# A change to a kernel

A Trainium2 kernel in raw Bass. Each change is traced through the code before it is run; then its result is given, and at the end why.

## The inputs

From the reference program:

~~~python
D_MODEL = 1024
BATCH = 1
SEQ = 128
DEPTH = 2
DEC_BATCH = 1
DEC_SEQ = 512
PAST_LEN = 128
GRID_W = 64
N_EVEN = (DEPTH + 1) // 2
N_ODD = DEPTH // 2
N_MOD = 6
RMS_EPS = 1e-6
ROPE_THETA = 10000.0
NEG_INF = -1e30
Q_BLOCK = 128
CONV_DIM = 512
CONV_W = 3
HEAD_DIM_B = 64
N_HEADS_B = 8
N_KV_B = 2
WINDOW = 128
BAND_BLOCK = 128
EVEN_IN = 3 * CONV_DIM + (N_HEADS_B + 2 * N_KV_B) * HEAD_DIM_B
EVEN_OUT = CONV_DIM + N_HEADS_B * HEAD_DIM_B
N_HEADS_C = 8
Q_LORA = 384
KV_LORA = 256
NOPE_C = 64
ROPE_C = 32
V_DIM_C = 64
MLA_SCALE = (NOPE_C + ROPE_C) ** -0.5
CHUNK = 128
N_GROUPS_D = 4
GROUP_DIM_D = 128
D_D = N_GROUPS_D * GROUP_DIM_D
ODD_IN = Q_LORA + KV_LORA + ROPE_C + 2 * D_D
ODD_OUT = N_HEADS_C * V_DIM_C + D_D
PEER_HEADS = 8
PEER_DK = 256
N_KEYS = 128
N_EXPERTS = N_KEYS * N_KEYS
PEER_TOPK = 16
PEER_BLOCK = 128
kernel_name = "hybrid_diffusion_prefix_step"
~~~

The reference program's inputs, by name, type and shape:

~~~text
x_prompt: float32 [1, 128, 1024]
x_sample: float32 [1, 512, 1024]
cache_attn_k: float32 [1, 1, 128, 2, 64]
cache_attn_v: float32 [1, 1, 128, 2, 64]
cache_mla_ckv: float32 [1, 1, 128, 256]
cache_mla_krope: float32 [1, 1, 128, 32]
c: float32 [1, 1024]
c_ctx: float32 [1024]
w_mod: float32 [2, 1024, 6144]
b_mod: float32 [2, 6144]
g_norm1: float32 [2, 1024]
g_norm2: float32 [2, 1024]
ev_w_in: float32 [1, 1024, 2304]
ev_conv_w: float32 [1, 3, 512]
ev_sink: float32 [1, 8]
ev_w_out: float32 [1, 1024, 1024]
od_w_in: float32 [1, 1024, 1696]
od_g_qnorm: float32 [1, 384]
od_w_uq: float32 [1, 384, 768]
od_g_kvnorm: float32 [1, 256]
od_w_ukv: float32 [1, 256, 1024]
od_g_sgu: float32 [1, 512]
od_w_spatial: float32 [1, 4, 128, 128]
od_b_spatial: float32 [1, 4, 128]
od_w_out: float32 [1, 1024, 1024]
peer_wq: float32 [2, 1024, 2048]
peer_subkeys: float32 [2, 8, 2, 128, 128]
peer_u: float32 [2, 16384, 1024]
peer_v: float32 [2, 16384, 1024]
g_final: float32 [1024]
~~~

## The kernel

This version passes the check below. Parts that the changes do not touch are left out, as marked.

~~~python
import concourse.bass as bass
from concourse import mybir
from contextlib import ExitStack
P = 128
D, KD = 1024, 8
NP_TOK, NL_TOK = 128, 512
T, NT = 640, 5
HALF = 320
NKEY, PICKS = 128, 128
NH = 8
EPS = 1e-6
SCALE_B, SCALE_C = 64.0 ** -0.5, 96.0 ** -0.5
SPLIT, FOUND = 8, 8
GROUP = 4
NEG = -1.0e30
def plan():
    chunks, products = [], []
    def add(layer, kind, n, made=1, size=1024, together=False):
        first = len(products)
        for i in range(n):
            if not together:
                first = len(products)
            if not together or i == n - 1:
                products.extend([(layer, kind, i, j, len(chunks)) for j in range(made)])
            chunks.append((layer, kind, i, size, first, first + made))
    add(0, "in", 18)
    add(0, "out", 8)
    add(0, "wq", 16)
    add(0, "u", 128)
    add(0, "v", 128, made=0)
    add(1, "dzv", 4, made=3, together=True)
    add(1, "in", 10)
    add(1, "ukv_v", 1, made=3)
    add(1, "head", 8, made=2, size=3 * 96 + 2 * 128)
    add(1, "out", 8)
    add(1, "wq", 16)
    add(1, "u", 128)
    add(1, "v", 128, made=0)
    return chunks, products
CHUNKS, PRODUCTS = plan()
def chunk_at(layer, kind):
    return next(n for n, c in enumerate(CHUNKS) if c[0] == layer and c[1] == kind)
def product_at(layer, kind):
    return next(n for n, c in enumerate(PRODUCTS) if c[0] == layer and c[1] == kind)
def build(nc, a):
# ... lines 46 to 48 left out
    with ctx:
# ... lines 50 to 53 left out
        def at(name, shape, off, dt=F):
            return nc.alloc_sbuf_tensor_at(name, shape, dt, offset=off)
        def sb(name, shape, dt=F):
# ... lines 57 to 61 left out
            off = end[0]
            end[0] += (size + 31) // 32 * 32
            return at(name, shape, off, dt)
        def sem(name):
            return ctx.enter_context(nc.semaphore(name))
        x = sb("x", [P, KD, T])
        act_at = end[0]
# ... lines 69 to 81 left out
        mod = sb("mod", [P, 2, 48, 2])
# ... lines 83 to 85 left out
        mod_v = sb("mod_v", [P, 3, 2])
# ... lines 87 to 99 left out
        work = end[0]
# ... lines 101 to 118 left out
        pt1 = at("pt1", [P, T], work + 51712)
        ws_t = at("ws_t", [P, 4, P], work)
        b_s = at("b_s", [1, 4, P], work + 2048)
        g_sgu = at("g_sgu", [P, 512], work + 4096)
        cq_hi = at("cq_hi", [P, 3, T], act_at, R)
        cq_lo = at("cq_lo", [P, 3, T], act_at + 7680, R)
        ckv_hi = at("ckv_hi", [P, 2, 768], act_at + 15360, R)
        ckv_lo = at("ckv_lo", [P, 2, 768], act_at + 21504, R)
        k_head = at("k_head", [96, 2, 768], act_at + 27648)
        q_head = at("q_head", [96, 2, T], act_at + 33792)
# ... lines 129 to 136 stand in the diff
        cand = at("cand", [P, NH, 16, 16], work + 40960)
        top_v = at("top_v", [P, 16, 16], work + 49152)
        top_i = at("top_i", [P, 16, 16], work + 50176, U32)
        top_f = at("top_f", [P, 16, 16], work + 51200)
        best = at("best", [P, NH, 16], work + 52224)
        place = at("place", [P, NH, 16], work + 52736, U32)
        part_i = at("part_i", [P, NH, 16], work + 53248, U32)
        part_f = at("part_f", [P, NH, 16], work + 53760)
        gates = [at(f"gates{i}", [P, NKEY, 32], work + 16384 * i) for i in range(2)]
# ... lines 146 to 150 left out
        p_his = at("p_his", [P, SPLIT, NL_TOK], act_at, R)
        p_los = at("p_los", [P, SPLIT, NL_TOK], act_at + 16384, R)
        found = at("found", [P, FOUND, D], work + 16384)
        total = at("total", [P, D], a_out_at)
        unread_v = at("unread_v", [P, D], tmp_at)
# ... lines 156 to 162 left out
        aux = [ctx.enter_context(nc.psum_tensor(f"aux{i}", [P, 2, 512], F)) for i in range(2)]
        const_in = sem("const_in")
        const1_in, cache_in, cache1_in = sem("const1_in"), sem("cache_in"), sem("cache1_in")
        raw_in = [sem(f"raw_in{i}") for i in range(SPLIT)]
        hi_done, lo_done, slot_ready = sem("hi_done"), sem("lo_done"), sem("slot_ready")
        made = sem("made")
        taken = [sem(f"taken{i}") for i in range(2)]
        mod_in = [sem(f"mod_in{i}") for i in range(8)]
        mod_b_in = [sem(f"mod_b_in{i}") for i in range(2)]
# ... lines 172 to 178 stand in the diff
        var_ready, rstd_ready = sem("var_ready"), sem("rstd_ready")
        h_ready, hi_ready, lo_ready = sem("h_ready"), sem("hi_ready"), sem("lo_ready")
        rope_done, rope_applied = sem("rope_done"), sem("rope_applied")
        s_done, s_read = sem("s_done"), sem("s_read")
        neg_ready, e_ready, p_ready = sem("neg_ready"), sem("e_ready"), sem("p_ready")
        pt_done, pt_ready, pv_done, pv_read = sem("pt_done"), sem("pt_ready"), sem("pv_done"), sem("pv_read")
        state_out = sem("state_out")
        mix_done, mix_read, vv_ready = sem("mix_done"), sem("mix_read"), sem("vv_ready")
        conv_ready, ss_ready, ss_inv, ss_root = sem("conv_ready"), sem("ss_ready"), sem("ss_inv"), sem("ss_root")
# ... lines 188 to 190 left out
        shifted, exp_done, picks_ready = sem("shifted"), sem("exp_done"), sem("picks_ready")
# ... lines 192 to 195 left out
        ag_in = [sem(f"ag_in{i}") for i in range(4)]
        p_made, p_hi, p_lo = sem("p_made"), sem("p_hi"), sem("p_lo")
        v_done, v_taken, v_sum = sem("v_done"), sem("v_taken"), sem("v_sum")
        hi_v, where_ready = sem("hi_v"), sem("where_ready")
        found_in = [sem(f"found_in{i}") for i in range(FOUND)]
        act_in = [sem(f"act_in{i}") for i in range(2)]
        part_ready, added, total_turned = sem("part_ready"), sem("added"), sem("total_turned")
        y_ready, y_out = sem("y_ready"), sem("y_out")
        block = ctx.enter_context(nc.Block())
# ... lines 205 to 210 stand in the diff
        BRIDGE = 1
        BUILT = 2
        OUT = {l: product_at(l, "out") for l in range(2)}
        WQ = {l: product_at(l, "wq") for l in range(2)}
        UM = {l: product_at(l, "u") for l in range(2)}
        IN = {l: product_at(l, "in") for l in range(2)}
        DZV = product_at(1, "dzv")
        UKV, HEAD = product_at(1, "ukv_v"), product_at(1, "head")
        UC = {l: chunk_at(l, "u") for l in range(2)}
        VC = {l: chunk_at(l, "v") for l in range(2)}
        PIECES = 2
        A_EARLY = EARLY * SPLIT // 2
        A_LATE = (NKEY - EARLY * SPLIT) // 4
        A_ALL = (A_EARLY + A_LATE, A_EARLY + A_LATE, A_LATE, A_LATE)
        BODIES = NKEY // SPLIT
# ... lines 226 to 245 left out
        def wait(eng, s, value):
            if not isinstance(value, int) or value > 0:
                eng.wait_ge(s, value)
        def has_taken(eng, m):
            eng.wait_ge(taken[m % 2], m // 2 + 1)
        def last_use(n):
# ... lines 252 to 254 left out
            return made, past
# ... lines 256 to 258 left out
        def landing(slot, size=1024):
            return w_in[:, slot, 0:size]
# ... lines 261 to 276 left out
        def _(sp):
            def load_chunk(n):
                if n >= SPLIT:
                    sp.wait_ge(*last_use(n - SPLIT))
                sp.dma_start(landing(n % SPLIT, CHUNKS[n][3]), source(n)).then_inc(raw_in[n % SPLIT], 16)
            for n in range(2):
                load_chunk(n)
            for n in range(BY_DVE):
                if n >= 5:
                    sp.wait_ge(mod_used, n - 4)
                sp.dma_start(w_mod[:, n % 5], a["w_mod"][0, n]).then_inc(mod_in[n % 5], 16)
                if n < FIRST_MOD - BY_DVE:
                    if n >= 3:
                        sp.wait_ge(mod_pe_used, n - 2)
                    sp.dma_start(w_mod[:, 5 + n % 3], a["w_mod0"][n]).then_inc(mod_in[5 + n % 3], 16)
            for l in range(2):
                tile = FIRST_MOD
                for n in range(0 if l else 1, len(CHUNKS)):
                    if CHUNKS[n][0] == l and CHUNKS[n][1] not in ("u", "v"):
                        if n >= 2:
                            load_chunk(n)
                        if l == 0:
                            for k in range(tile, tile + MOD_BESIDE.get(n, 0)):
                                if k >= FIRST_MOD + 2:
# ... lines 301 to 313 stand in the diff
                      .then_inc(raw_in[slot], 16)
                def load_ag(c, u):
                    if not (isinstance(c, int) and c < 4):
                        sp.wait_ge(p_lo, NKEY * l + c - 3)
                    for w, src in enumerate((a["act_s"], a["gate_s"])):
                        sp.dma_start(ag[:, u % 4, w], src[l, bass.ds(c, 1), :, P:T].rearrange("o p n -> (o p) n"))\
                          .then_inc(ag_in[u % 4], 16)
                for u in range(GROUP):
                    sp.wait_ge(*last_use(VC[l] + u - SPLIT))
                    load_values(u, u)
                for k in range(2):
                    sp.wait_ge(gates_out[k], 16 * PIECES * 2 * (NT - 1) * (l + 1))
                for s in range(2):
                    sp.wait_ge(a_st[s], 32 * (A_ALL[s] * l + SPLIT // 2))
                for u in range(GROUP):
                    load_ag(u, u)
                for u in range(GROUP, SPLIT):
                    sp.wait_ge(*last_use(VC[l] + u - SPLIT))
                    load_values(u, u)
# ... lines 333 to 340 stand in the diff
                    for u in range(SPLIT):
# ... lines 342 to 351 stand in the diff
            sp.wait_ge(y_out, 16 * KD)
            sp.wait_ge(state_out, 16 * 4)
        @block.gpsimd
        def _(pool):
            def low(l, n, slot, size):
                pool.wait_ge(hi_done, n + 1 - NKEY * l)
                pool.tensor_tensor(w_lo[:, slot, 0:size], landing(slot, size),
                                   w_hi[:, slot, 0:size].bitcast(F), ALU.subtract).then_inc(lo_done, 1)
            def split_chunk(n):
                slot, size = n % SPLIT, CHUNKS[n][3]
                pool.wait_ge(raw_in[slot], 16 * (n // SPLIT + 1))
                pool.tensor_copy(w_hi[:, slot, 0:size], landing(slot, size)).then_inc(hi_done, 1)
                low(CHUNKS[n][0], n, slot, size)
            def split_loop(l):
                first = UC[l]
                with pool.Fori(0, BODIES) as i:
                    for u in range(SPLIT):
                        n = first + u
                        pool.wait_ge(raw_in[n % SPLIT], 16 * (n // SPLIT + 1) + 16 * i)
                        pool.sem_inc(slot_ready, 1)
                        pool.tensor_copy(w_hi[:, n % SPLIT, :], landing(n % SPLIT)).then_inc(hi_done, 1)
                        low(l, n + SPLIT * i, n % SPLIT, 1024)
            rows_of_v = a["v"].rearrange("l c p n -> (l c p) n")
            def fetch_row(l, k):
                if PICKS * l + k >= FOUND:
                    pool.wait_ge(added, PICKS * l + k - FOUND + 1)
                pool.indirect_dma_start(found[:, k % FOUND, :], None, rows_of_v,
                                        bass.IndirectOffsetOnAxis(ap=where_i[:, 0, k:k + 1], axis=0))\
                    .then_inc(found_in[k % FOUND], 16)
            def fetch_act(l, k):
                pool.indirect_dma_start(pick_act[:, k:k + 1], None, act_p[l],
                                        bass.IndirectOffsetOnAxis(ap=where_i[:, 1, k:k + 1], axis=0))\
                    .then_inc(act_in[k // 4 % 2], 16)
            def values_of(l):
# ... lines 386 to 390 left out
                for c in range(NKEY):
# ... lines 392 to 396 left out
                    slot = (VC[l] + c) % SPLIT
                    pool.wait_ge(hi_v, NKEY * l + c + 1)
                    pool.tensor_tensor(w_lo[:, slot, :], landing(slot), w_hi[:, slot, :].bitcast(F),
# ... lines 400 to 410 left out
        def _(pe):
# ... lines 412 to 416 left out
            def linear_step(out, w, width, k, kt, hi, lo, n, off=0):
                wh = w_hi[:, w, off + k * width:off + (k + 1) * width]
                wl = w_lo[:, w, off + k * width:off + (k + 1) * width]
# ... lines 420 to 422 left out
            def linear(out, w, width, kt, hi, lo, n, off=0):
                for k in range(kt):
                    mm = linear_step(out, w, width, k, kt, hi, lo, n, off)
                return mm
            def by_feature(m, width=P, kt=KD, hi=a_hi, lo=a_lo, cols=HALF, off=0):
                bank, w = begin(m)
                for h in range(2):
                    mm = linear(bank[0:width, h, 0:cols], w, width, kt, hi, lo,
                                slice(h * cols, (h + 1) * cols), off)
                mm.then_inc(made, 1)
            def by_feature_pair(m, ready):
                pair = [begin(m), begin(m + 1)]
                for k in range(KD):
                    pe.wait_ge(lo_ready, ready + k + 1)
                    for bank, w in pair:
# ... lines 438 to 440 left out
                        if k == KD - 1:
                            mm.then_inc(made, 1)
            def by_token(m, tiles, width, kt=KD, hi=a_hi, lo=a_lo, weights=None, ready=None):
# ... lines 444 to 457 left out
                mm.then_inc(made, 1)
# ... lines 459 to 496 left out
            for k in range(KD):
                norm_sum(k)
                if k < FIRST_MOD - BY_DVE:
                    pe.wait_ge(mod_in[5 + k % 3], 16 * (k // 3 + 1))
                    for kt in range(KD):
                        mm = pe.matmul(aux[1][:, 0, 2 * k:2 * k + 2], w_mod[:, 5 + k % 3, kt * P:(kt + 1) * P],
# ... lines 503 to 521 left out
            def weigh(v):
# ... lines 523 to 527 left out
                for c, tile in enumerate(tiles):
# ... lines 529 to 569 left out
            def experts(l):
                def expert(m0, w, split_value, taken_value, beside=0, between=None):
# ... lines 572 to 574 left out
                    for h in range(2):
                        n = slice(h * HALF, (h + 1) * HALF)
                        for k in range(KD):
                            mm = linear_step(acc[m0 % 2][:, h, 0:HALF], w, P, k, KD, a_hi, a_lo, n)
                            if h == 1 and k == KD - 1:
                                mm.then_inc(made, 1)
                            if KD * h + k in spots:
                                between()
                with pe.Fori(0, EARLY) as i:
                    for u in range(SPLIT):
                        expert(UM[l] + u, (UC[l] + u) % SPLIT, UC[l] + u + 1 + SPLIT * i,
                               (UM[l] + u) // 2 + (SPLIT // 2) * i)
                for c in range(SPLIT * EARLY, SPLIT * EARLY + BRIDGE):
                    expert(UM[l] + c, (UC[l] + c) % SPLIT, UC[l] + c + 1, (UM[l] + c) // 2)
                pe.wait_ge(picks_ready, l + 1)
# ... lines 590 to 596 left out
                def gates_of_four(n, q):
                    wait(pe, gate_read, n - 3)
# ... lines 599 to 605 left out
                def late(i):
                    for k in range(2):
# ... lines 608 to 611 left out
                        for u in range(SPLIT):
                            c = SPLIT * (EARLY + k) + BRIDGE + u
                            expert(UM[l] + c, (UC[l] + c) % SPLIT, UC[l] + c + 1 + 2 * SPLIT * i,
                                   (UM[l] + c) // 2 + SPLIT * i, BUILT, next_four)
                late(0)
                with pe.Fori(1, NT - 1) as i:
                    late(i)
                for c in range(NKEY - SPLIT + BRIDGE, NKEY):
                    expert(UM[l] + c, (UC[l] + c) % SPLIT, UC[l] + c + 1, (UM[l] + c) // 2)
# ... lines 621 to 629 left out
                def values(i, first=False, past=SPLIT):
                    for u in range(past):
                        chunk_ready(i, u)
                        for dt in range(KD):
                            if first and u == 0 and dt == 0:
                                pe.wait_ge(gate_read, GROUPS * (l + 1))
                            if first and u == 0 and dt == 4:
                                for m in (UM[l] + NKEY - 2, UM[l] + NKEY - 1):
# ... lines 638 to 641 left out
                with pe.Fori(1, BODIES - 1) as i:
                    values(i)
                values(BODIES - 1, past=GROUP)
                for u in range(GROUP, SPLIT):
                    chunk_ready(BODIES - 1, u)
# ... lines 647 to 669 left out
            for i, tiles in enumerate(((0, 1), (2, 3), (4,))):
# ... lines 671 to 699 left out
            def head_product(h, which):
# ... lines 701 to 704 left out
                width, kt, hi, lo, cols, off = ((96, 3, cq_hi, cq_lo, HALF, 0),
# ... lines 706 to 708 left out
                for half in range(2):
                    mm = linear(acc[1][0:width, half, 0:cols], w, width, kt, hi, lo,
                                slice(half * cols, (half + 1) * cols), off)
                mm.then_inc(made, 1)
# ... lines 713 to 736 left out
            for v in range(NUNIT):
# ... lines 738 to 757 left out
                for c, tile in enumerate(tiles):
# ... lines 759 to 764 left out
        def _(act):
            act.dma_start(c_all[:], a["c_all"]).then_inc(c_in, 16)
# ... lines 767 to 774 left out
            act.activation(c_all[:], c_all[:], ACT.Silu).then_inc(silu_ready, 1)
# ... lines 776 to 791 left out
            def high(n):
                l, row = n // 2, (0, 3)[n % 2]
                for k in range(KD):
                    act.wait_ge(h_ready, KD * n + k + 1)
                    for c, cols in ((0, slice(0, P)), (1, slice(P, T))):
                        h = tmp[:, k % 2, cols]
                        act.activation(h, h, ACT.Identity, bias=mod[:, l, KD * row + k, c:c + 1],
                                       scale=gain[:, n, k, c:c + 1]).then_inc(modulated, 1)
                    act.wait_ge(modulated, 2 * (KD * n + k + 1))
                    act.activation(a_hi[:, k, :], tmp[:, k % 2, :], ACT.Copy).then_inc(hi_ready, 1)
            def take(m, out, in_, func=ACT.Copy):
                act.wait_ge(made, m + 1)
# ... lines 804 to 819 left out
            act.wait_ge(made, m + 1)
# ... lines 821 to 831 left out
            for u in range(NUNIT + 4):
# ... lines 833 to 846 left out
                if u < NUNIT:
# ... lines 848 to 850 left out
                    act.activation(s_sb[:, u % 4, 0:n], s_sb[:, u % 4, 0:n], ACT.Exp, bias=st[:, 1:2],
                                   accum_out=st[:, 2:3])
                    act.activation(st[:, 3:4], sink[:, hd:hd + 1], ACT.Exp, bias=st[:, 1:2]).then_inc(e_ready, 1)
                if u in MIXED_AT:
                    k = MIXED_AT.index(u)
                    if k == 0:
                        act.wait_ge(made, OUT[0])
                        act.wait_ge(conv_ready, 4)
                    act.activation(a_hi[:, k, :], y[:, k, :], ACT.Copy).then_inc(hi_ready, 1)
            def out_and_route(l):
# ... lines 861 to 866 left out
                act.wait_ge(made, OUT[l])
# ... lines 868 to 878 left out
            def experts(l):
                def activation(slot, m0, made_value, stores, taken_value, c):
                    out = a_out[:, slot, :] if slot < 2 else tmp[:, slot - 2, :]
                    act.wait_ge(made, made_value)
                    wait(act, a_st[slot], 32 * stores)
                    act.activation(halves(out), feature(m0), ACT.Gelu_apprx_tanh).then_inc(taken[m0 % 2], 1)
                    act.wait_ge(taken[m0 % 2], taken_value)
                    act.dma_start(a["act_s"][l, bass.ds(c, 1), :, P:T].rearrange("o p n -> (o p) n"), out[:, P:T])\
                       .then_inc(a_st[slot], 16)
                    act.dma_start(act_p_rows[l][bass.ds(c, 1)].rearrange("o p n -> (o p) n"), out[:, 0:P])\
                       .then_inc(a_st[slot], 16)
                def late_stores(c):
                    return A_ALL[c % 4] * l + (A_EARLY if c % 4 < 2 else 0) + (c - EARLY * SPLIT) // 4
                def early(i):
                    for u in range(SPLIT):
                        m0 = UM[l] + u
                        activation(u % 2, m0, m0 + 1 + SPLIT * i, A_ALL[u % 2] * l + u // 2 + 4 * i,
                                   m0 // 2 + 1 + 4 * i, SPLIT * i + u)
                early(0)
                with act.Fori(1, EARLY) as i:
                    early(i)
                act.wait_ge(shifted, l + 1)
                gate_in = picks[:, 2, :, :]
                act.activation(gate_in, gate_in, ACT.Exp).then_inc(exp_done, 1)
                for c in range(SPLIT * EARLY, SPLIT * EARLY + BRIDGE):
                    m0 = UM[l] + c
                    activation(c % 4, m0, m0 + 1, late_stores(c), m0 // 2 + 1, c)
                for n in range(12 * l, 12 * l + 12):
                    t, w = 1 + (n - 12 * l) // 3, n % 3
                    act.wait_ge(turned, n + 1)
                    act.activation(picks_t[:, w, t * P:(t + 1) * P], aux[(n % 4) // 2][:, n % 2, 0:P],
                                   ACT.Copy).then_inc(turned_read, 1)
                def store_gates(k, piece, first_token):
                    keys = slice(NKEY // PIECES * piece, NKEY // PIECES * (piece + 1))
                    act.dma_start(a["gate_s"][l, keys, :, bass.ds(first_token, 32)].rearrange("e p t -> p e t"),
                                  gates[k][:, keys, :]).then_inc(gates_out[k], 16)
                def late(i):
                    for k in range(2):
                        q = 0
                        for u in range(SPLIT):
                            c = SPLIT * (EARLY + k) + BRIDGE + u
                            m0 = UM[l] + c
                            activation(c % 4, m0, m0 + 1 + 16 * i, late_stores(c) + 4 * i,
                                       m0 // 2 + 1 + 8 * i, c + 16 * i)
                            for _ in range(BUILT):
# ... lines 924 to 926 left out
                                if qq == 0:
                                    wait(act, gates_out[half], 16 * PIECES * (2 * (NT - 1) * l + k + 2 * i))
# ... lines 929 to 937 left out
                with act.Fori(1, NT - 1) as i:
                    late(i)
                def high_v(i, u):
                    slot = (VC[l] + u) % SPLIT
                    act.wait_ge(raw_in[slot], 16 * ((VC[l] + u) // SPLIT + 1) + 16 * i)
                    act.activation(w_hi[:, slot, :], landing(slot), ACT.Copy).then_inc(hi_v, 1)
                def high_p(i, u):
                    n = NKEY * l + u + SPLIT * i
                    act.wait_ge(p_made, n + 1)
                    if isinstance(i, int) and i == 0:
                        act.wait_ge(made, UM[l] + NKEY)
# ... lines 949 to 951 left out
                for c in range(NKEY - SPLIT + BRIDGE, NKEY):
                    m0 = UM[l] + c
# ... lines 954 to 963 left out
                with act.Fori(1, BODIES) as i:
# ... lines 965 to 969 left out
            def x_complete(l):
                return lambda k: act.wait_ge(v_taken, 16 * l + ADDS.index(("prompt", k)) + 1)
# ... lines 972 to 982 left out
            for t in range(NT):
                if t:
                    act.wait_ge(ss_ready, t)
                act.activation(rstd[:, 0:512], vv[:, t, :], ACT.Square, accum_out=ss[:, t:t + 1])\
# ... lines 987 to 1033 left out
            def take_head(h, which):
                m = HEAD + 2 * h + which
                act.wait_ge(made, m + 1)
# ... lines 1037 to 1040 left out
            for u in range(NUNIT + 2):
# ... lines 1042 to 1053 left out
                if u < NUNIT:
# ... lines 1055 to 1059 left out
                    act.activation(p_sb[:, u % 2, 0:n], flat0[u % 2][:, 0:n], ACT.Exp, bias=st[:, 1:2],
                                   scale=SCALE_C, accum_out=st[:, 2:3]).then_inc(s_read, 1)
# ... lines 1062 to 1066 left out
        def _(dve):
            steps = [0]
            def note(ins):
                ins.then_inc(dve_step, 1)
# ... lines 1071 to 1073 left out
            def step(ins):
                note(ins)
                settle()
            norm = [0]
            def variance(tiles=KD):
                dve.wait_ge(sq_used, SQ[norm[0]] + tiles)
                step(dve.tensor_scalar(halves(rstd[:]), aux[0][:, :, 0:HALF], 1.0 / (P * tiles), EPS,
                                       ALU.mult, ALU.add))
# ... lines 1082 to 1084 left out
            def normed(s):
                for k in range(KD + 1):
                    if k < KD:
# ... lines 1088 to 1090 left out
                        dve.tensor_tensor(h, x[:, k, :], rstd[:], ALU.mult).then_inc(h_ready, 1)
# ... lines 1092 to 1095 left out
            def add_to_x(k, l, row, banks, free):
                parts = [(slice(0, P), banks[0][:, 0:P], 0), (slice(P, HALF), banks[0][:, P:HALF], 1),
                         (slice(HALF, T), banks[1][:, 0:HALF], 1)]
                for i, (cols, src, c) in enumerate(parts):
                    ins = dve.scalar_tensor_tensor(x[:, k, cols], src, mod[:, l, KD * row + k, c:c + 1],
                                                   x[:, k, cols], ALU.mult, ALU.add)
                    if i < 2:
                        note(ins)
                ins.then_inc(free, 1)
            def rotate(i, src, bank, cos_sin, mult_rows=P):
                t = rstd[0:mult_rows, 0:NL_TOK]
                dve.wait_ge(rope_done, i + 1)
                note(dve.tensor_tensor(t, bank, cos_sin[:, 1, :], ALU.mult))
                step(dve.tensor_tensor(src, src, cos_sin[:, 0, :], ALU.mult))
                dve.tensor_tensor(src, src, t, ALU.add).then_inc(rope_applied, 1)
                dve.wait_ge(rope_applied, i + 1)
            def modulate(w, out):
                for c in range(2):
                    ins = dve.tensor_tensor_reduce(out=unread[:], in0=w, in1=c_all[:, c, :],
                                                   scale=1.0, scalar=0.0, op0=ALU.mult, op1=ALU.add,
                                                   accum_out=out[:, c:c + 1])
                    if c == 0:
                        step(ins)
                ins.then_inc(mod_used, 1)
            def add_bias(l, first=0, past=48):
                step(dve.tensor_tensor(mod[:, l, first:past], mod[:, l, first:past],
                                       b_mod[:, l, first:past].unsqueeze(2).to_broadcast([P, past - first, 2]),
                                       ALU.add))
            dve.wait_ge(silu_ready, 1)
            for k in range(BY_DVE):
                dve.wait_ge(mod_in[k % 5], 16 * (k // 5 + 1))
                modulate(w_mod[:, k % 5, :], mod[:, 0, k, :])
# ... lines 1128 to 1130 left out
            step(dve.tensor_copy(mod[:, 0, BY_DVE:FIRST_MOD],
                                 aux[1][:, 0, 0:2 * (FIRST_MOD - BY_DVE)].rearrange("p (k c) -> p k c", c=2)))
            add_bias(0, 0, FIRST_MOD)
            def gains(n):
                row = (1, 4)[n % 2]
                step(dve.scalar_tensor_tensor(gain[:, n], mod[:, n // 2, KD * row:KD * row + KD, :], 1.0,
                                              g_norm[:, n, :].unsqueeze(2).to_broadcast([P, KD, 2]),
                                              ALU.add, ALU.mult))
            gains(0)
            step(dve.tensor_copy(iota_b[:], iota[:]))
            step(dve.tensor_tensor_reduce(out=unread[:, 0:P], in0=ident[:], in1=iota[:], scale=1.0, scalar=0.0,
                                          op0=ALU.mult, op1=ALU.add, accum_out=tok[:]))
# ... lines 1143 to 1147 left out
            def modulate_b(tiles):
                for k in tiles:
                    dve.wait_ge(mod_b_in[k % 2], 16 * ((k - FIRST_MOD) // 2 + 1))
                    modulate(w_mod_b[:, k % 2, :], mod[:, 0, k, :])
# ... lines 1152 to 1156 left out
            for j in range(4):
# ... lines 1158 to 1160 left out
                dve.wait_ge(made, m + 1)
                has_taken(dve, m - 1)
                bank = acc[m % 2]
                note(dve.tensor_tensor(u_pad[:, 1:129], bank[:, 0, 0:P], gate_c[:, 0:P], ALU.mult))
                note(dve.tensor_tensor(u_pad[:, 131:323], bank[:, 0, P:HALF], gate_c[:, P:HALF], ALU.mult))
                dve.tensor_tensor(u_pad[:, 323:643], bank[:, 1, 0:HALF], gate_c[:, HALF:T], ALU.mult)\
                   .then_inc(taken[m % 2], 1)
                has_taken(dve, m)
                step(dve.tensor_scalar(conv[:], u_pad[:, 0:642], conv_w[:, j, 0:1], None, ALU.mult))
                for w in (1, 2):
                    step(dve.scalar_tensor_tensor(conv[:], u_pad[:, w:w + 642], conv_w[:, j, w:w + 1], conv[:],
                                                  ALU.mult, ALU.add))
                has_taken(dve, m - 2)
                note(dve.tensor_tensor(y[:, j, 0:P], y[:, j, 0:P], conv[:, 0:P], ALU.mult))
                dve.tensor_tensor(y[:, j, P:T], y[:, j, P:T], conv[:, 130:642], ALU.mult).then_inc(conv_ready, 1)
# ... lines 1176 to 1181 left out
            for u in range(NUNIT + 3):
                if u - 2 in MIXED_AT:
                    low_part(MIXED_AT.index(u - 2), 1)
                if u >= 3:
# ... lines 1186 to 1188 left out
                    step(dve.tensor_tensor(st[:, 4:5], st[:, 2:3], st[:, 3:4], ALU.add))
                    step(dve.reciprocal(st[:, 5:6], st[:, 4:5]))
                    dve.tensor_scalar(s_sb[:, v % 4, 0:n], s_sb[:, v % 4, 0:n], st[:, 5:6], None, ALU.mult)\
                       .then_inc(p_ready, 1)
                if u < NUNIT:
# ... lines 1194 to 1198 left out
                    ins = dve.tensor_scalar(s_sb[:, u % 4, 0:P], s_bank(u)[:, 0:P], SCALE_B, None, ALU.mult)
                    if b > 0:
                        note(ins)
                        skip = P * (local(b)[0] - b)
                        ins = dve.scalar_tensor_tensor(s_sb[:, u % 4, P:n], s_bank(u)[:, P:n], SCALE_B,
                                                       mask[:, skip:skip + n - P], ALU.mult, ALU.add)
                    ins.then_inc(s_read, 1)
                    dve.wait_ge(s_read, u + 1)
                    step(dve.reduce_max(st[:, 0:1], s_sb[:, u % 4, 0:n], AX.X))
                    dve.tensor_scalar(st[:, 1:2], st[:, 0:1], sink[:, hd:hd + 1], -1.0, ALU.max, ALU.mult)\
                       .then_inc(neg_ready, 1)
            def out_and_route(l):
# ... lines 1211 to 1214 left out
                for k in range(KD):
                    m = OUT[l] + k
                    dve.wait_ge(made, m + 1)
# ... lines 1218 to 1240 left out
            def route(l):
                four = [P, NH, 16, 16]
                for t in range(NT):
# ... lines 1244 to 1246 left out
                    step(dve.tensor_tensor(cand[:], side[0][:, :, 0, :].unsqueeze(3).to_broadcast(four),
                                           side[0][:, :, 1, :].unsqueeze(2).to_broadcast(four), ALU.add))
                    top16(NH, best, place, lambda h: cand[:, h].rearrange("p i j -> p (i j)"))
                    for s, (amount, op) in enumerate(((4, ALU.logical_shift_right), (15, ALU.bitwise_and))):
# ... lines 1251 to 1253 left out
                                               iota[:, 0:16].unsqueeze(1).unsqueeze(1).to_broadcast(four),
                                               ALU.is_equal))
                        step(dve.tensor_tensor(cand[:], cand[:],
                                               side[1][:, :, s, :].unsqueeze(2).to_broadcast(four), ALU.mult))
                        step(dve.tensor_reduce(picks[:, s, t, :].rearrange("p (h k) -> p h k", h=NH), cand[:],
                                               AX.X, ALU.add))
                    gate = picks[:, 2, t, :].rearrange("p (h k) -> p h k", h=NH)
                    ins = dve.tensor_tensor(gate, best[:], best[:, :, 0:1].to_broadcast([P, NH, 16]),
                                            ALU.subtract)
                    if t < NT - 1:
                        step(ins)
                ins.then_inc(shifted, 1)
                dve.wait_ge(exp_done, l + 1)
                every = picks[:, 2, :, :].rearrange("p t (h k) -> p (t h) k", h=NH)
                sums = cand[:].rearrange("p h i j -> p (h i j)")[:, 0:NT * NH]
                step(dve.tensor_reduce(sums, every, AX.X, ALU.add))
                step(dve.reciprocal(sums, sums))
                step(dve.scalar_tensor_tensor(where[:, 0, :], picks[:, 1, 0, :], float(P), picks[:, 0, 0, :],
                                              ALU.mult, ALU.add))
                step(dve.tensor_scalar(where[:, 1, :], where[:, 0, :], float(NP_TOK), tok[:, 0:1],
                                       ALU.mult, ALU.add))
                dve.tensor_tensor(every, every, sums.unsqueeze(2).to_broadcast([P, NT * NH, 16]), ALU.mult)\
                   .then_inc(picks_ready, 1)
# ... lines 1277 to 1282 stand in the diff
                    step(dve.tensor_copy(part_b[:, P:T], gate))
                    step(dve.tensor_tensor(rest, gate, part_b[:, P:T], ALU.subtract))
                    step(dve.tensor_copy(gate, part_b[:, P:T]))
            def experts(l):
                def one_hots(i):
                    for q in range(32):
                        n = GROUPS * l + q + 32 * i
                        wait(dve, hot_used, n - 1)
                        for j in range(4):
                            tok = 4 * q + j
                            column = bass.ds(P + P * i + tok, 1)
                            dve.tensor_scalar(one_a[:, tok % 8, :], iota_b[:], picks_t[:, 0, column], None,
                                              ALU.is_equal)
                            ins = dve.scalar_tensor_tensor(
                                one_b[:, tok % 8], iota_b[:].unsqueeze(1).to_broadcast([P, 3, NKEY]),
                                picks_t[:, 1, column], picks_t[:, 2:5, column].to_broadcast([P, 3, NKEY]),
                                ALU.is_equal, ALU.mult)
                        ins.then_inc(hot_ready, 1)
                one_hots(0)
                with dve.Fori(1, NT - 1) as i:
                    one_hots(i)
                def form(i, k):
                    n = NKEY * l + k + SPLIT * i
                    dve.wait_ge(ag_in[k % 4], 32 * (32 * l + k // 4 + 1) + 64 * i)
                    dve.tensor_tensor(ag[:, k % 4, 0, :], ag[:, k % 4, 0, :], ag[:, k % 4, 1, :], ALU.mult)\
                       .then_inc(p_made, 1)
                def low_p(i, k):
                    n = NKEY * l + k + SPLIT * i
# ... lines 1311 to 1326 stand in the diff
                    cols = slice(4 * half, 4 * half + 4)
                    dve.tensor_tensor(part_now[:, cols], pick_act[:, bass.ds(8 * q + 4 * half, 4)],
                                      picks[:, 2, 0, bass.ds(8 * q + 4 * half, 4)], ALU.mult)\
                       .then_inc(part_ready, 1)
                    dve.wait_ge(part_ready, 2 * OCTETS * l + half + 1 + 2 * q)
                def add_row(q, half, j, first=False):
                    k = PICKS * l + 4 * half + j + SPLIT * q
                    u = 4 * half + j
                    dve.wait_ge(found_in[u], 16 * (OCTETS * l + 1) + 16 * q)
                    wait(dve, added, k)
                    if first:
                        dve.tensor_scalar(total[:], found[:, u, :], part_now[:, u:u + 1], None, ALU.mult)\
                           .then_inc(added, 1)
                    else:
                        dve.scalar_tensor_tensor(total[:], found[:, u, :], part_now[:, u:u + 1], total[:],
# ... lines 1342 to 1349 stand in the diff
                        add_row(q, half, u % 4, first and u % 4 == 0)
                    low_p(i, u)
                def body(i):
                    for u in range(SPLIT):
                        half = (u // 4 + 1) % 2
                        chunk(i, u, i - 1 if half else i, half)
                for u in range(4):
                    chunk(0, u)
                for u in range(4, SPLIT):
                    chunk(0, u, 0, 0, first=True)
                with dve.Fori(1, BODIES) as i:
                    body(i)
                parts(BODIES - 1, 1)
                for j in range(4):
                    add_row(BODIES - 1, 1, j)
                for n, (side, k) in enumerate(ADDS):
                    if side == "latent":
                        if k < KD - 1:
                            dve.wait_ge(v_sum, (KD - 1) * l + k + 1)
                        else:
                            dve.wait_ge(v_done, NKEY * (l + 1))
                        cols, src, c = slice(P, T), v_bank(k), 1
                    else:
                        dve.wait_ge(total_turned, l + 1)
                        cols, src, c = slice(0, P), v_bank(k // 4)[:, k % 4 * P:(k % 4 + 1) * P], 0
                    dve.scalar_tensor_tensor(x[:, k, cols], src, mod[:, l, 40 + k, c:c + 1], x[:, k, cols],
# ... lines 1376 to 1382 stand in the diff
            add_bias(1)
            gains(2)
            variance()
            normed(3)
            dve.wait_ge(ss_ready, NT)
            step(dve.tensor_scalar(ss[:, 0:NT], ss[:, 0:NT], 1.0 / 512, EPS, ALU.mult, ALU.add))
            dve.reciprocal(ss[:, 0:NT], ss[:, 0:NT]).then_inc(ss_inv, 1)
            dve.wait_ge(ss_root, 1)
            dve.wait_ge(const1_in, 16 * N_CONST1)
            for t in range(NT):
                dve.scalar_tensor_tensor(vv[:, t, :], vv[:, t, :], ss[:, t:t + 1], g_sgu[:], ALU.mult, ALU.mult)\
                   .then_inc(vv_ready, 1)
            for first, tiles, t in ((0, 3, cq), (3, 2, ckv)):
                variance(tiles)
                for k in range(tiles):
                    dve.scalar_tensor_tensor(t[:, k, :], t[:, k, :], g_small[:, first + k:first + k + 1], rstd[:],
                                             ALU.mult, ALU.mult).then_inc(lat_norm, 1)
# ... lines 1400 to 1402 left out
            for n in range(NT):
                dve.wait_ge(mix_done, n + 1)
                part = y[:, 4:8, n * P:(n + 1) * P]
                dve.tensor_tensor(part, part, aux[1][:, n % 2, :].rearrange("p (g t) -> p g t", g=4), ALU.mult)\
# ... lines 1407 to 1412 left out
                for src, cols in parts:
                    ins = dve.tensor_tensor(lo[:, k, cols], src, hi[:, k, cols].bitcast(F), ALU.subtract)
                    if cols.stop < parts[-1][1].stop:
                        note(ins)
                ins.then_inc(lat_lo, 1)
            dve.wait_ge(cache1_in, 16 * 4)
            rotate(5, kr[:, NP_TOK:T], aux[1][0:32, 1, :], kr_rope, 32)
            for i in range(2):
                note(dve.tensor_copy(k_head[64:96, i, 0:P], kr[:, 0:P]))
                ins = dve.tensor_copy(k_head[64:96, i, 2 * P:768], kr[:, P:T])
                if i == 0:
                    note(ins)
            ins.then_inc(kr_ready, 1)
# ... lines 1426 to 1429 left out
            for u in range(NUNIT + 2):
                if u >= 2:
# ... lines 1432 to 1436 left out
                    dve.tensor_scalar(p_sb[:, v % 2, 0:n], p_sb[:, v % 2, 0:n], st[:, 5:6], None, ALU.mult)\
# ... lines 1438 to 1440 left out
                if u < NUNIT:
# ... lines 1442 to 1444 left out
                    dve.tensor_scalar(st[:, 1:2], st[:, 0:1], -SCALE_C, None, ALU.mult).then_inc(neg_ready, 1)
# ... lines 1446 to 1449 left out
            for k in range(KD):
                dve.scalar_tensor_tensor(y[:, k, :], x[:, k, :], g_norm[:, 4, k:k + 1], rstd[:],
                                         ALU.mult, ALU.mult).then_inc(y_ready, 1)
# ... lines 1453 to 1481 left out
def layout(i):
# ... lines 1483 to 1492 left out
    o["c_all"] = np.broadcast_to(np.stack([i["c_ctx"], i["c"][0]]), (P, 2, D))
    o["w_mod"] = i["w_mod"].transpose(0, 2, 1).reshape(2, 48, P, D)
    o["w_mod0"] = chunks(i["w_mod"][0][:, 10 * P:16 * P])
# ... lines 1496 to 1528 left out
    o["v"] = i["peer_v"].reshape(2, NKEY, NKEY, D).transpose(0, 2, 1, 3)
    return o
_OUTS = {"y": (P, KD, T), "new_k": (P, P), "new_v": (P, P), "new_ckv": (P, 2, P), "new_kr": (32, P)}
def kernel(**inputs):
# ... lines 1533 to 1551 left out
    y = r["out_y"].transpose(2, 1, 0).reshape(T, D)
# ... lines 1553 to 1557 left out
~~~

## The check

Each version is built for the chip and then run in the instruction-level simulator with its race detector on. The run must end, and the outputs must be finite and agree with the reference within bounds. A version can fail by a data race, a semaphore race, a deadlock, NaN or inf, wrong values, a read of memory that it has not written, or a refusal by the build. The simulator fills memory that was never written with NaN and refuses most reads of bytes that still belong to an earlier tile.

## Change 1, to the kernel above

~~~diff
--- before.py
+++ after.py
@@ -129,8 +129,9 @@
         c_all = at("c_all", [P, 2, D], work + 54272)
         w_mod = at("w_mod", [P, 8, D], work)
         w_mod_b = at("w_mod_b", [P, 2, D], work + 44608)
-        w_mod_v = [at(f"w_mod_v{i}", [P, D], off) for i, off in
-                   enumerate((work + 49152, act_at + 32768, act_at + 36864))]
+        w_mod_v = at("w_mod_v", [P, D], work + 49152)
+        w_mod_u = at("w_mod_u", [P, 4, D], work)
+        unread_u = at("unread_u", [P, 2, D], work + 16384)
         unread = at("unread", [P, D], a_out_at)
         scores = at("scores", [P, NT, 16, NKEY], work)
         subk = at("subk", [P, 16, NKEY], work + 40960)
@@ -172,7 +173,8 @@
         x_in, ones_in, c_cols_in, c_ready = sem("x_in"), sem("ones_in"), sem("c_cols_in"), sem("c_ready")
         mod_pe_used = sem("mod_pe_used")
         mod_used, silu_ready = sem("mod_used"), sem("silu_ready")
-        mod_v_in = [sem(f"mod_v_in{i}") for i in range(3)]
+        mod_v_in = sem("mod_v_in")
+        mod_u_in, mod_u_used = [sem(f"mod_u_in{i}") for i in range(4)], sem("mod_u_used")
         mod_v_used, mod_v_sum, c_in = sem("mod_v_used"), sem("mod_v_sum"), sem("c_in")
         dve_step, modulated = sem("dve_step"), sem("modulated")
         sq_ready, sq_used = sem("sq_ready"), sem("sq_used")
@@ -205,6 +207,8 @@
         N_CONST, N_CONST1 = 10, 5
         BY_DVE = 10
         FIRST_MOD = 16
+        MODS_U = 32
+        MODS_AT = range(6 * SPLIT, 8 * SPLIT)
         MOD_BESIDE = {1: 2, **{n: 3 for n in range(6, 10)}, **{n: 2 for n in range(10, 19)}}
         MOD_BEFORE_ROPE, MOD_BEFORE_CONV = 14, (6, 4, 4, 4)
         EARLY = 7
@@ -301,13 +305,25 @@
                                     sp.wait_ge(mod_used, k - 1 - (FIRST_MOD - BY_DVE))
                                 sp.dma_start(w_mod_b[:, k % 2], a["w_mod"][0, k]).then_inc(mod_b_in[k % 2], 16)
                             tile += MOD_BESIDE.get(n, 0)
-                with sp.Fori(0, BODIES) as i:
+                def load_inputs(c, u):
+                    slot = (UC[l] + u) % SPLIT
+                    sp.wait_ge(made, UM[l] - SPLIT + 1 + c)
+                    sp.dma_start(landing(slot), a["u"][l, bass.ds(c, 1)].rearrange("o p n -> (o p) n"))\
+                      .then_inc(raw_in[slot], 16)
+                if l == 0:
+                    with sp.Fori(0, MODS_AT.start // SPLIT) as i:
+                        for u in range(SPLIT):
+                            load_inputs(u + SPLIT * i, u)
+                    sp.wait_ge(picks_ready, 1)
+                    for c in MODS_AT:
+                        load_inputs(c, c % SPLIT)
+                        for t in (2 * (c - MODS_AT.start), 2 * (c - MODS_AT.start) + 1):
+                            if t >= 4:
+                                sp.wait_ge(mod_u_used, t - 3)
+                            sp.dma_start(w_mod_u[:, t % 4, :], a["w_mod"][1, t]).then_inc(mod_u_in[t % 4], 16)
+                with sp.Fori(0 if l else MODS_AT.stop // SPLIT, BODIES) as i:
                     for u in range(SPLIT):
-                        slot = (UC[l] + u) % SPLIT
-                        sp.wait_ge(made, UM[l] - SPLIT + 1 + u + SPLIT * i)
-                        sp.dma_start(landing(slot),
-                                     a["u"][l, bass.ds(SPLIT * i + u, 1)].rearrange("o p n -> (o p) n"))\
-                          .then_inc(raw_in[slot], 16)
+                        load_inputs(u + SPLIT * i, u)
                 def load_values(c, u):
                     slot = (VC[l] + u) % SPLIT
                     sp.dma_start(landing(slot), a["v"][l, bass.ds(c, 1)].rearrange("o p n -> (o p) n"))\
@@ -333,8 +349,7 @@
                 for s in range(4):
                     sp.wait_ge(a_st[s], 32 * A_ALL[s] * (l + 1))
                 if l == 0:
-                    for u in range(3):
-                        sp.dma_start(w_mod_v[u][:], a["w_mod"][1, u]).then_inc(mod_v_in[u], 16)
+                    sp.dma_start(w_mod_v[:], a["w_mod"][1, MODS_U]).then_inc(mod_v_in, 16)
                 for u in range(GROUP, SPLIT):
                     load_ag(u, u)
                 with sp.Fori(1, BODIES) as i:
@@ -342,10 +357,10 @@
                         load_ag(u + SPLIT * i, u)
                         sp.wait_ge(v_done, NKEY * l - SPLIT + u + 1 + SPLIT * i)
                         load_values(u + SPLIT * i, u)
-                        if l == 0 and u < 3:
-                            sp.wait_ge(mod_v_used, u + 1 - 3 + 3 * i)
-                            sp.dma_start(w_mod_v[u][:], a["w_mod"][1, bass.ds(u + 3 * i, 1)]
-                                         .rearrange("o p n -> (o p) n")).then_inc(mod_v_in[u], 16)
+                        if l == 0 and u == 0:
+                            sp.wait_ge(mod_v_used, i)
+                            sp.dma_start(w_mod_v[:], a["w_mod"][1, bass.ds(MODS_U + i, 1)]
+                                         .rearrange("o p n -> (o p) n")).then_inc(mod_v_in, 16)
             for k in range(KD):
                 sp.wait_ge(y_ready, k + 1)
                 sp.dma_start(a["y"][:, k, :], y[:, k, :]).then_inc(y_out, 16)
@@ -1277,6 +1292,15 @@
                 if l:
                     step(dve.tensor_scalar(where[:, 0, :], where[:, 0, :], float(NKEY * P), None, ALU.add))
                 dve.tensor_copy(where_i[:], where[:]).then_inc(where_ready, 1)
+                if l == 0:
+                    for t in range(MODS_U):
+                        dve.wait_ge(mod_u_in[t % 4], 16 * (t // 4 + 1))
+                        wait(dve, mod_u_used, t)
+                        for c in range(2):
+                            ins = dve.tensor_tensor_reduce(out=unread_u[:, c, :], in0=w_mod_u[:, t % 4, :],
+                                                           in1=c_all[:, c, :], scale=1.0, scalar=0.0, op0=ALU.mult,
+                                                           op1=ALU.add, accum_out=mod[:, 1, t, c:c + 1])
+                        ins.then_inc(mod_u_used, 1)
                 dve.wait_ge(turned_read, 12 * (l + 1))
                 for part in range(2):
                     gate, rest = picks_t[:, 2 + part, P:T], picks_t[:, 3 + part, P:T]
@@ -1311,16 +1335,15 @@
                     dve.wait_ge(p_hi, n + 1)
                     dve.tensor_tensor(p_los[:, k, :], ag[:, k % 4, 0, :], p_his[:, k, :].bitcast(F), ALU.subtract)\
                        .then_inc(p_lo, 1)
-                def modulate_v(i, s):
-                    dve.wait_ge(mod_v_in[s], 16 + 16 * i)
-                    w, c_v = w_mod_v[s], c_all
+                def modulate_v(i):
+                    dve.wait_ge(mod_v_in, 16 + 16 * i)
                     for c in range(2):
-                        wait(dve, mod_v_sum, 2 * s + c + 6 * i)
-                        dve.tensor_tensor_reduce(out=unread_v[:], in0=w[:], in1=c_v[:, c, :], scale=1.0, scalar=0.0,
-                                                 op0=ALU.mult, op1=ALU.add, accum_out=mod_v[:, s, c:c + 1])\
-                           .then_inc(mod_v_sum, 1)
-                    dve.wait_ge(mod_v_sum, 2 * s + 2 + 6 * i)
-                    dve.tensor_copy(mod[:, 1, bass.ds(3 * i + s, 1), :], mod_v[:, s:s + 1, :])\
+                        wait(dve, mod_v_sum, c + 2 * i)
+                        dve.tensor_tensor_reduce(out=unread_v[:], in0=w_mod_v[:], in1=c_all[:, c, :], scale=1.0,
+                                                 scalar=0.0, op0=ALU.mult, op1=ALU.add,
+                                                 accum_out=mod_v[:, 0, c:c + 1]).then_inc(mod_v_sum, 1)
+                    dve.wait_ge(mod_v_sum, 2 + 2 * i)
+                    dve.tensor_copy(mod[:, 1, bass.ds(MODS_U + i, 1), :], mod_v[:, 0:1, :])\
                        .then_inc(mod_v_used, 1)
                 def parts(q, half):
                     dve.wait_ge(act_in[half], 64 * (OCTETS * l + 1) + 64 * q)
@@ -1342,8 +1365,8 @@
                                                  ALU.mult, ALU.add).then_inc(added, 1)
                 def chunk(i, u, q=None, half=0, first=False):
                     form(i, u)
-                    if l == 0 and u in (3, 5, 7):
-                        modulate_v(i, (3, 5, 7).index(u))
+                    if l == 0 and u == 5:
+                        modulate_v(i)
                     if q is not None:
                         if u % 4 == 0:
                             parts(q, half)
@@ -1376,7 +1399,7 @@
                                              ALU.mult, ALU.add).then_inc(v_taken, 1)
                 dve.wait_ge(v_taken, 16 * (l + 1))
                 if l == 0:
-                    dve.wait_ge(mod_v_used, 48)
+                    dve.wait_ge(mod_v_used, 48 - MODS_U)
             out_and_route(0)
             route(0)
             experts(0)
~~~

### Trace

1. The diff, hunk by hunk.
 - SBUF: the three `w_mod_v` buffers become one `[P, D]` at work + 49152. New are `w_mod_u` `[P, 4, D]` at work and `unread_u` `[P, 2, D]` at work + 16384.
 - Semaphores: `mod_v_in` becomes a single one. New are four `mod_u_in` and one `mod_u_used`.
 - Constants: `MODS_U = 32`, `MODS_AT = range(48, 64)`.
 - SP, u chunks: the one `Fori(0, BODIES)` becomes, for l = 0, a loop of 6 trips, `sp.wait_ge(picks_ready, 1)`, 16 unrolled loads each with two tiles of `w_mod`, then a loop over trips 8..15. For l = 1 it stays at 0..15.
 - SP, values: one `w_mod_v` load at the start, then one per trip.
 - DVE `route`: for l = 0, 32 trips of two `tensor_tensor_reduce` after `where_ready`.
 - DVE `modulate_v`, `chunk` and the last wait: one tile per body, count 48 - 32 = 16.

2. Buffers. `w_mod_u` is 4 * 1024 * 4 = 16384 bytes, so work .. work + 16384; `unread_u` is 8192 bytes, so work + 16384 .. work + 24576. Both lie inside `scores` (5 * 16 * 128 * 4 = 40960 bytes from work) and over the two `gates` buffers. Does a DMA into `w_mod_u` overwrite live scores? The DMA is behind `sp.wait_ge(picks_ready, 1)`, and `picks_ready` is raised by the DVE multiply of `every`, after the loop over NT tiles in `route` that uses the scores. Does ACT write `gates` over unread tiles? Gate building needs `hot_ready`, raised in `one_hots`, which follows the 32 trips in the DVE's own stream. No fault is shown here; tensors defined in left-out lines cannot be placed.

3. The `mod_u` ring. Tile t goes to slot t % 4; SP waits `mod_u_used >= t - 3` for t >= 4, so tile 4 waits for 1, that is tile 0 consumed. The DVE waits `mod_u_in[t % 4] >= 16 * (t // 4 + 1)`: t = 0 gives 16, t = 17 gives 80 on slot 1, t = 31 gives 128 on slot 3. Each slot has at most one DMA in flight, as the Trainium skill (DMA: Bandwidth & Descriptors) asks of a DMA semaphore. The two reduces of a trip write different halves of `unread_u` and different columns of `mod`; the next trip waits `mod_u_used >= t`. Operands are SBUF on both sides. The counts agree.

4. The `mod_v` chain. The first load is tile 32 and gives 16; body i waits `16 + 16 * i`. SP at trip i waits `mod_v_used >= i`, then loads tile 32 + i. At i = 1 that is tile 33 after body 0's copy; at i = 15 it is tile 47 after 15 copies. `mod_v_sum` rises by 2 per body, and the waits `c + 2 * i` and `2 + 2 * i` match. The closing wait 48 - 32 = 16 equals the BODIES = 128 / 8 = 16 copies. This closes.

5. The new SP order. Are u chunks loaded by anyone else? The earlier SP loop takes only chunks with `CHUNKS[n][1] not in ("u", "v")`, so `load_inputs` is the source of every u chunk of layer 0. In front of `sp.wait_ge(picks_ready, 1)` stands `sp.Fori(0, MODS_AT.start // SPLIT)`, which is `Fori(0, 6)`: chunks c = 0..47. Chunk 48 is issued only after `picks_ready` is 1. SP executes this stream in order and cannot pass the wait.

6. What does `picks_ready` need? In DVE `route(0)` the increment follows `dve.wait_ge(exp_done, l + 1)`, so `exp_done >= 1`. `exp_done` is raised in ACT's `experts`: `act.activation(gate_in, gate_in, ACT.Exp).then_inc(exp_done, 1)`. In ACT's stream that line comes after `early(0)` and `act.Fori(1, EARLY)`. `EARLY` is 7 in the diff's own context, so trips 0..6, eight activations each: c = 0..55. The Exp stands behind 56 activations, while SP has delivered 48 chunks.

7. The numbers at the border. Chunks before u in layer 0: 18 + 8 + 16 = 42, so UC = 42; products likewise, so UM = 42. ACT's trip i = 6, u = 0 calls `activation` with `made_value = m0 + 1 + SPLIT * i` = 42 + 1 + 48 = 91, and `act.wait_ge(made, made_value)` stands first in it. `made` reaches 42 + 48 = 90 after experts 0..47.

8. Can PE make expert 48 without the load? Its chunk is 90, in slot 90 % 8 = 2. Pool waits in `split_loop` on `raw_in[2] >= 16 * (42 // 8 + 1) + 16 * 6` = 96 + 96 = 192. Loads into slot 2 so far: n = 2, 10, 18, 26, 34 (five), then c = 0, 8, 16, 24, 32, 40 (six), eleven in all, or 176. Pool therefore stops there. PE's `Fori(0, EARLY)` calls its seventh trip with split value `UC[l] + u + 1 + SPLIT * i` = 91, the count of split chunks, which Pool cannot supply; its own wait line inside `expert` is left out, but Pool's is printed.

9. The cycle is therefore: SP waits for `picks_ready`; DVE waits for `exp_done` in front of it; ACT waits for `made` 91 in front of the Exp; PE needs chunk 90 split; Pool waits for `raw_in[2]` 192; SP owes that load. Might DVE raise `picks_ready` earlier? It has one printed increment, after the `exp_done` wait. Might ACT raise `exp_done` earlier? The printed line is after the early loop. In the old code SP waited only on `made`, so chunks 48..55 arrived without `picks_ready`.

10. Is the stall dependent on timing? No: each link is program order on one engine or an unmet count, so every schedule stops after the 48th expert. The new accesses to `w_mod_u` and `unread_u` lie behind the SP wait, so none of them can fail beforehand.

11. Weighing. The tile rings, counts and operands of the new code agree. The certain fault is `sp.wait_ge(picks_ready, 1)` placed before chunks 48..55 while ACT's Exp stands behind activations 48..55. The forecast is a deadlock in layer 0's early experts, with `made` at 90.

Verdict before the run: it deadlocks (chance of passing: 3 in 100).

### Result

The version deadlocked.

~~~text
DeadlockException: Deadlock detected!
simulate(): machine quiescent with 15 timeline(s) still parked — deadlock:
  Core 0: ACT waits for PE, PE waits for PL, PL waits for SP, SP waits for DVE, DVE waits for ACT.
  The program has branches, so an instruction said to be still to come may never run.
  Core 0: ACT is stuck at I-31824 (FusedRegOps, just before kernel.py:899):
~~~

## Trying a fix

Step 9 of the trace found this ring; the message names it: ACT on PE, PE on PL (Pool), PL on SP, SP on DVE, DVE on ACT. `MODS_AT` must start at chunk 56. Its stop stays 64: load 71 would need `made` 106, with DVE still owed tiles before `one_hots`. So eight chunks carry four tiles each.

~~~diff
--- before.py
+++ after.py
@@ -209,5 +209,5 @@
         FIRST_MOD = 16
         MODS_U = 32
-        MODS_AT = range(6 * SPLIT, 8 * SPLIT)
+        MODS_AT = range(7 * SPLIT, 8 * SPLIT)
         MOD_BESIDE = {1: 2, **{n: 3 for n in range(6, 10)}, **{n: 2 for n in range(10, 19)}}
         MOD_BEFORE_ROPE, MOD_BEFORE_CONV = 14, (6, 4, 4, 4)
@@ -318,5 +318,5 @@
                     for c in MODS_AT:
                         load_inputs(c, c % SPLIT)
-                        for t in (2 * (c - MODS_AT.start), 2 * (c - MODS_AT.start) + 1):
+                        for t in range(4 * (c - MODS_AT.start), 4 * (c - MODS_AT.start) + 4):
                             if t >= 4:
                                 sp.wait_ge(mod_u_used, t - 3)
~~~

Chunks 0..55 now load before the wait, so ACT reaches its Exp with `made` at 98. Loads 56..63 need `made` 91..98, all reached by then. Tiles 0..31 still pass in order through four slots with the same counts, and DVE finishes them before `one_hots`. The remaining risk is a race over `w_mod_u` or `unread_u` with a tensor from left-out lines, which the deadlock would have hidden; the printed overlaps look ordered. Chance of passing: 85 in 100.

The patched version passed the check.

The pass confirms that layer 0 gets past its early experts and that the 32 tiles close with four per load; the patched version was not run on a chip. The patch cures the fault. It gives up the spread of tiles over sixteen u loads, starting eight chunks later. As far as the printed lines show, moving ACT's Exp and its `shifted` wait ahead of the seventh early trip would also open the ring.

## Why change 1 failed

The deciding rule is in the code: each engine keeps its program order, and a wait whose count depends on a load that stands behind it in the same engine's stream is never met. Before the change SP's u loads waited only on `made`, so no load of the early experts stood behind `picks_ready`. A chip would hang too; the Trainium skill's page on debugging hangs lists unsatisfiable semaphore waits as a cause.

The trace in hindsight. Step 6 decided it, by setting ACT's 56 activations before the Exp against 48 delivered chunks; the counts of steps 7 and 8 hold on recounting. Step 8 rests in part on PE's left-out wait inside `expert`, which it says; the message confirms that link. Step 2's order of `gates` behind `hot_ready` runs through left-out lines, and the failing run stopped before it. It also stopped before the tile rings of steps 3 and 4, whose lines are printed. The patched version ran through these places and passed, with the ring of step 3 unchanged in its slots and counts but fed at four tiles per load. No second fault showed.

To carry over. When a wait on a late signal is put into a load queue, count the loads issued before it and compare with the work that every engine on the signal's path must finish first. Check the load queue's own back-pressure waits against the same path, since moving the first wait alone can leave a second cycle.
